# A change to a kernel

A Trainium2 kernel in raw Bass for eight cores. Each change is traced through the code before it is run; then its result is given, and at the end why.

## The inputs

From the reference program:

~~~python
D_MODEL = 1024
BATCH = 1
SEQ = 512
DEPTH = 1
HEAD_DIM = 64
MIX_WIDTH = D_MODEL
FOX_WIDTH = MIX_WIDTH // 2
NSA_WIDTH = MIX_WIDTH - FOX_WIDTH
FOX_HEADS = FOX_WIDTH // HEAD_DIM
NSA_HEADS = NSA_WIDTH // HEAD_DIM
NSA_KV_HEADS = 2
NSA_GROUP = NSA_HEADS // NSA_KV_HEADS
NSA_KV_WIDTH = NSA_KV_HEADS * HEAD_DIM
Q_BLOCK = 128
CMP_BLOCK = 32
CMP_STRIDE = 16
CMP_HIDDEN = 2 * HEAD_DIM
SLC_BLOCK = 64
N_SELECT = 16
WINDOW = 512
ROPE_THETA = 10000.0
RMS_EPS = 1e-6
SLC_RATIO = SLC_BLOCK // CMP_STRIDE
CMP_PAD_LEFT = CMP_BLOCK // CMP_STRIDE - 1
N_OVERLAP = (SLC_BLOCK + CMP_BLOCK) // CMP_STRIDE - 1
IN_SPLITS = (FOX_WIDTH, FOX_WIDTH, FOX_WIDTH, FOX_HEADS, FOX_WIDTH,
             NSA_WIDTH, NSA_KV_WIDTH, NSA_KV_WIDTH, NSA_KV_WIDTH, NSA_KV_WIDTH,
             NSA_KV_WIDTH, NSA_KV_WIDTH, 3 * NSA_HEADS, NSA_WIDTH)
IN_WIDTH = 4 * FOX_WIDTH + FOX_HEADS + 2 * NSA_WIDTH + 6 * NSA_KV_WIDTH + 3 * NSA_HEADS
kernel_name = 'hybrid_fox_nsa_block'
def setup_inputs(seed: int = 0) -> dict:
    key = jax.random.key(seed)
    ks = jax.random.split(key, 16)
    f32 = jnp.float32
    def nrm(k, shape, fan_in):
        return jax.random.normal(k, shape, f32) * (fan_in ** -0.5)
    flat = CMP_BLOCK * HEAD_DIM
    return {
        'x': jax.random.normal(ks[0], (BATCH, SEQ, D_MODEL), f32),
        'c': jax.random.normal(ks[1], (BATCH, D_MODEL), f32),
        'g_pre': 1.0 + 0.05 * jax.random.normal(ks[2], (DEPTH, D_MODEL), f32),
        'g_post': 1.0 + 0.05 * jax.random.normal(ks[3], (DEPTH, D_MODEL), f32),
        'w_ada': nrm(ks[4], (DEPTH, D_MODEL, 3 * D_MODEL), D_MODEL),
        'b_ada': 0.01 * jax.random.normal(ks[5], (DEPTH, 3 * D_MODEL), f32),
        'w_in': nrm(ks[6], (DEPTH, D_MODEL, IN_WIDTH), D_MODEL),
        'b_forget': jax.random.uniform(ks[7], (DEPTH, FOX_HEADS), f32, 3.0, 6.0),
        'w_cmp_k1': nrm(ks[8], (DEPTH, flat, CMP_HIDDEN), flat),
        'w_cmp_k2': nrm(ks[9], (DEPTH, CMP_HIDDEN, HEAD_DIM), CMP_HIDDEN),
        'w_cmp_v1': nrm(ks[10], (DEPTH, flat, CMP_HIDDEN), flat),
        'w_cmp_v2': nrm(ks[11], (DEPTH, CMP_HIDDEN, HEAD_DIM), CMP_HIDDEN),
        'pe_cmp_k': 0.1 * jax.random.normal(ks[12], (DEPTH, CMP_BLOCK, HEAD_DIM), f32),
        'pe_cmp_v': 0.1 * jax.random.normal(ks[13], (DEPTH, CMP_BLOCK, HEAD_DIM), f32),
        'w_out': nrm(ks[14], (DEPTH, MIX_WIDTH, D_MODEL), MIX_WIDTH),
    }
def setup_inputs(seed=0):
    import zlib
    import numpy as np
    out = dict(_drawn_inputs(seed))
    spreads = {}
    factors = {'b_ada': 4.216, 'pe_cmp_k': 8.0, 'pe_cmp_v': 3.267}
    for name, (base, spread) in spreads.items():
        noise = np.random.default_rng([zlib.crc32(name.encode()), seed]).standard_normal(out[name].shape)
        drawn = base * np.exp(spread * noise) if base else spread * noise
        out[name] = jnp.asarray(drawn.astype(out[name].dtype))
    for name, factor in factors.items():
        out[name] = (out[name] * factor).astype(out[name].dtype)
    return out
~~~

## The kernel

This version passes the check below. Parts that the changes do not touch are left out, as marked.

~~~python
from contextlib import ExitStack
import concourse.bass as bass
from concourse import mybir
F32 = mybir.dt.float32
R32 = mybir.dt.float32r
ALU = mybir.AluOpType
ACT = mybir.ActivationFunctionType
AX_X = mybir.AxisListType.X
NCORES = 8
P = 128
SEQ = 512
DM = 1024
HD = 64
OWN = SEQ // NCORES
NT = SEQ // P
KD = DM // P
FOX_W = DM // 2
FOX_H = FOX_W // HD
NSA_H = FOX_H
NPAIR = FOX_H // 2
KV_W = 2 * HD
CMP_BLOCK, CMP_STRIDE = 32, 16
NCMP = (SEQ - CMP_BLOCK) // CMP_STRIDE + 1
NC = NCMP + 1
KC = CMP_BLOCK * HD // P
XW = SEQ + OWN
EPS = 1e-6
NEG = -1.0e30
QSCALE = HD ** -0.5
C_FQ, C_FK, C_FV, C_FF = 0, FOX_W, 2 * FOX_W, 3 * FOX_W
C_FZ = C_FF + FOX_H
C_NQ = C_FZ + FOX_W
C_KC = C_NQ + FOX_W
C_VC, C_KS, C_VS, C_KW, C_VW = (C_KC + i * KV_W for i in range(1, 6))
C_NG = C_KC + 6 * KV_W
C_NZ = C_NG + 3 * NSA_H
V_C, V_GPRE, V_BSHIFT, V_BSCALE, V_PEK, V_PEV, V_END = 0, 8, 16, 24, 32, 64, 96
K_ID, K_PAIR, K_CMASK, K_END = 0, P, 2 * P, 2 * P + NC
T_KC, T_KS, T_KW, T_VC, T_FK0, T_FK1 = range(6)
W6 = 6 * P
VN_W = 2 * KV_W + FOX_H
W2ND = 2 * P + VN_W
UNITS = []
# ... lines 44 to 50 left out
UNIT = {u: n for n, u in enumerate(UNITS)}
WIDTH = dict(ada=1024, w6=W6, wq=1024, w2nd=W2ND, w1k=1024, w1v=1024, fv=FOX_W, gate=1024, wz=1024, wo=1024)
NRAW = 11
SPLIT = [u for u in UNITS if u[0] in ("w6", "w2nd", "fv")]
SPLITN = {u: n for n, u in enumerate(SPLIT)}
NSPLIT = 4
XPARTS = ((0, 2), (2, 4), (4, 6), (6, 7), (7, 8))
XPIECE = (0, 0, 1, 1, 2, 2, 3, 4)
INST = [(i, b) for i in range(NPAIR) for b in range(2)] + [(j, None) for j in range(NPAIR)]
NI = len(INST)
N_NSA = 2 * NPAIR
def landed(u):
    return 16 * (UNIT[u] // NRAW + 1)
def core_program(nc, d):
    with ExitStack() as ctx:
        def sb(name, shape, dt=F32, scope=None):
            return (scope or ctx).enter_context(nc.sbuf_tensor(name, shape, dt))
        def sem(name):
            return ctx.enter_context(nc.semaphore(name))
        bank = [ctx.enter_context(nc.psum_tensor(f"bank{i}", [P, 512], F32)) for i in range(8)]
        ADA_BANK, MISC_BANK = bank[6], bank[7]
        Q_BANK, NG_BANK, Z_BANK = bank[6], bank[7], bank[7]
        S_BANK, PT_BANK, ON_BANK = bank[4:6], bank[6], bank[7]
        OF_BANK, YT_BANK, G_BANK, OUT_BANK = (bank[0], bank[3]), bank[1], bank[1], bank[2]
# ... lines 75 to 88 left out
        mask_n = sb("mask_n", [P, SEQ], R32)
        mask_f = sb("mask_f", [P, SEQ], R32)
        selm_r = sb("selm_r", [P, NPAIR + 1, P], R32)
        kon = sb("kon", [P, K_END])
        ones = sb("ones", [P, P])
        vecT = sb("vecT", [P, V_END])
        cs = sb("cs", [P, 2, SEQ])
# ... lines 96 to 104 left out
        gates = sb("gates", [P, 12])
# ... lines 106 to 133 left out
        with ExitStack() as mid:
            t_swap = sb("t_swap", [P, 3, SEQ], F32, mid)
            k32 = sb("k32", [P, 3, SEQ], F32, mid)
            B = sb("B", [P, 2, KC, 2, NCMP], F32, mid)
# ... lines 138 to 149 left out
        ctx.enter_context(nc.sbuf_tensor("region", [P, 7680], F32))
        with ExitStack() as ffs:
            mask_raw = sb("mask_raw", [P, SEQ], F32, ffs)
            selm_raw = sb("selm_raw", [P, NPAIR + 1, P], F32, ffs)
# ... lines 154 to 156 left out
        cols_in, kon_in, cs_in, small_in, mask_in, rows_in, xres_in, ng_in = (sem(n) for n in (
            "cols_in", "kon_in", "cs_in", "small_in", "mask_in", "rows_in", "xres_in", "ng_in"))
        x_in = [sem(f"x_in{i}") for i in range(len(XPARTS))]
        fills_done, consts_done = sem("fills_done"), sem("consts_done")
# ... lines 161 to 165 left out
        h_hi_done, own_done, h_cut = sem("h_hi_done"), sem("own_done"), sem("h_cut")
        hi_done, split_done, split_used = sem("hi_done"), sem("split_done"), sem("split_used")
        acc_ready, acc_copied, fk_lo_done = sem("acc_ready"), sem("acc_copied"), sem("fk_lo_done")
        fk_ready, fk_hi_done = sem("fk_ready"), sem("fk_hi_done")
        swapped, cos_done = sem("swapped"), sem("cos_done")
        sin_done, k32_done, nk_hi_done, nk_done = (sem(n) for n in ("sin_done", "k32_done", "nk_hi_done", "nk_done"))
        q_used, ng_ready, ng_tanh, gates_done = (sem(n) for n in ("q_used", "ng_ready", "ng_tanh", "gates_done"))
        qfox_done, qnsa_done, qT_ready, q_hi_done, q_cut = (sem(n) for n in (
            "qfox_done", "qnsa_done", "qT_ready", "q_hi_done", "q_cut"))
        b_done, hid_mid, hid_rows, hid_copied, hid_ready, hid_tanh, hid_done, hid4_done = (sem(n) for n in (
            "b_done", "hid_mid", "hid_rows", "hid_copied", "hid_ready", "hid_tanh", "hid_done", "hid4_done"))
        kc2_ready, kcb_hi_done, kcb_done, vc2_ready, vcz_done = (sem(n) for n in (
            "kc2_ready", "kcb_hi_done", "kcb_done", "vc2_ready", "vcz_done"))
        vn_ready, vn_act, vn_dve, fv_ready, fv_act, fv_dve = (sem(n) for n in (
            "vn_ready", "vn_act", "vn_dve", "fv_ready", "fv_act", "fv_dve"))
        ffT_ready, ff_abs, ff_e, ff_ln, ff_cum, ff_hi, ff_hi0, ff_lo = (sem(n) for n in (
            "ffT_ready", "ff_abs", "ff_e", "ff_ln", "ff_cum", "ff_hi", "ff_hi0", "ff_lo"))
        sc_ready, c_masked, c_shift, c_exp, c_prob, pcT_ready, pcT_copied = (sem(n) for n in (
            "sc_ready", "c_masked", "c_shift", "c_exp", "c_prob", "pcT_ready", "pcT_copied"))
        s_ready, max_done, exp_done, p_ready, pt_ready, pt_copied, pv_done = (sem(n) for n in (
# ... lines 186 to 198 left out
            released["wz", _k] = (z_used, _k + 1)
        for _w, kind in enumerate(("w1k", "w1v")):
            released[kind, 0] = (hid_mid, _w + 1)
            released[kind, 1] = (hid_rows, _w + 1)
        for u in SPLIT:
            released[u] = (split_done, SPLITN[u] + 1)
        def wait_split_slot(eng, n):
            if n >= NSPLIT:
                eng.wait_ge(split_used, n - NSPLIT + 1)
        block = ctx.enter_context(nc.Block())
        @block.sync
        def _(sp):
            for i, (k0, k1) in enumerate(XPARTS):
                sp.dma_start(xT[:, k0:k1, :], d["xT"][:, k0:k1, :]).then_inc(x_in[i], 16)
            sp.dma_start(kon[:, :], d["consts"]).then_inc(kon_in, 16)
            for n, u in enumerate(UNITS):
                if n >= NRAW:
                    sp.wait_ge(*released[UNITS[n - NRAW]])
                kind, i = u
                w = WIDTH[kind]
                sp.dma_start(raw[:, n % NRAW, 0:w], d[kind][i]).then_inc(raw_landed[n % NRAW], 16)
                if u == ("w6", 5):
                    sp.dma_start(cs[:, :, :], d["rope_k"]).then_inc(cs_in, 16)
                    sp.dma_start(csq[:, :, :], d["rope_q"]).then_inc(cs_in, 16)
                if u == ("w6", 6):
                    sp.dma_start(wng[:, :, :], d["w_ng"]).then_inc(ng_in, 16)
                    sp.dma_start(w2k[:, 0, :], d["w2k"]).then_inc(small_in, 16)
                    sp.dma_start(w2k[:, 1, :], d["w2k"]).then_inc(small_in, 16)
                    sp.dma_start(w2v[:, :], d["w2v"]).then_inc(small_in, 16)
                    sp.dma_start(bf[:, :], d["b_forget"]).then_inc(small_in, 16)
                if u == ("wq", 4):
                    sp.dma_start(mask_raw[:, :], d["mask"]).then_inc(mask_in, 16)
                    sp.dma_start(selm_raw[:, :, :], d["selm"]).then_inc(mask_in, 16)
                if u == ("gate", 7):
                    sp.dma_start(rows[:, :, :], d["rows"]).then_inc(rows_in, 16)
                    sp.dma_start(xres[:, :], d["x_own"]).then_inc(xres_in, 16)
            sp.wait_ge(o_done, 1)
            sp.dma_start(d["out"], o_sb[:, :]).then_inc(stored, 16)
            sp.wait_ge(stored, 16)
        @block.gpsimd
        def _(pool):
            def link(ins):
                link.n += 1
                ins.then_inc(pool_own, 1)
                pool.wait_ge(pool_own, link.n)
            link.n = 0
            pool.memset(ones[:, :], 1.0).then_inc(fills_done, 1)
            pool.memset(mhalf[:, :], -0.5).then_inc(fills_done, 1)
            pool.memset(q_bd[:, :, :], 0.0).then_inc(fills_done, 1)
            pool.memset(vcz[:, :, :, :], 0.0).then_inc(fills_done, 1)
            pool.memset(hid[:, :, :], 0.0).then_inc(fills_done, 1)
            pool.memset(hsum[:, :], 0.0).then_inc(fills_done, 1)
            pool.wait_ge(fills_done, 2)
            pool.wait_ge(var_done, 3)
            pool.tensor_tensor(rstd_col[:, :], var[:, :], mhalf[:, :], ALU.pow).then_inc(root_done, 1)
            def low(n):
                u = SPLIT[n]
                w = WIDTH[u[0]]
                pool.wait_ge(hi_done, n + 1)
                s = n % NSPLIT
                pool.tensor_tensor(w_lo[:, s, 0:w], raw[:, UNIT[u] % NRAW, 0:w], w_hi[:, s, 0:w].bitcast(F32),
                                   ALU.subtract).then_inc(split_done, 1)
            def sine(i):
                pool.wait_ge(cs_in, 32)
                pool.wait_ge(swapped, 4 * i + 4)
                pool.tensor_tensor(t_swap[:, i, :], t_swap[:, i, :], cs[:, 1, :], ALU.mult).then_inc(sin_done, 1)
            for n in range(KD + 2):
                low(n)
            for i in range(3):
                sine(i)
            for n in range(KD + 2, len(SPLIT)):
                low(n)
            pool.wait_ge(ovar_done, 1)
            pool.tensor_tensor(rstd_o[:, :], ssq[:, 1:2], mhalf[:, 0:1], ALU.pow).then_inc(orstd_done, 1)
        @block.scalar
        def _(act):
            act.dma_start(vecT[:, :], d["vec_cols"]).then_inc(cols_in, 16)
            act.wait_ge(cols_in, 16)
            act.activation(silc[:, 1, :], vecT[:, V_C:V_C + KD], ACT.Tanh, scale=0.5).then_inc(tanhc_done, 1)
            for k in range(KD):
                act.wait_ge(x_in[XPIECE[k]], 16)
# ... lines 280 to 283 left out
            def high(n):
                u = SPLIT[n]
                w = WIDTH[u[0]]
                act.wait_ge(raw_landed[UNIT[u] % NRAW], landed(u))
                wait_split_slot(act, n)
                act.activation(w_hi[:, n % NSPLIT, 0:w], raw[:, UNIT[u] % NRAW, 0:w], ACT.Copy).then_inc(hi_done, 1)
            for c in range(KD):
# ... lines 291 to 293 left out
                   .then_inc(h_hi_done, 1)
                if c == 0:
                    act.wait_ge(xo_done, 1)
                    act.activation(rstd[:, 0:SEQ], bank[1][:, :], ACT.Copy).then_inc(rstd_done, 1)
                    act.activation(rstd[:, SEQ:XW], bank[2][:, 0:OWN], ACT.Copy).then_inc(rstd_done, 1)
                act.activation(h_own[:, c, :], xT[:, c, SEQ:XW], ACT.Identity, bias=shift[:, c:c + 1])\
                   .then_inc(own_done, 1)
            high(8)
            high(9)
            for i in (T_KC, T_KS, T_KW):
                act.wait_ge(acc_ready, i + 1)
                for q in range(4):
                    act.activation(t_swap[32 * q:32 * q + 32, i, :], bank[i][32 * (q ^ 1):32 * (q ^ 1) + 32, :], ACT.Copy)\
                       .then_inc(swapped, 1)
            for j in range(2):
                if j == 0:
                    act.wait_ge(acc_ready, T_FK0 + 1)
                else:
                    act.wait_ge(split_used, KD)
                act.activation(fk_hi[:, j, :], bank[T_FK0 + j][:, :], ACT.Copy).then_inc(acc_copied, 1)
            act.wait_ge(ng_ready, 1)
            for h in range(2):
                act.activation(gates[HD * h:HD * h + HD, :], NG_BANK[0:OWN, 12 * h:12 * h + 12], ACT.Tanh, scale=0.5)\
                   .then_inc(ng_tanh, 1)
            def q_high(half):
                act.wait_ge(qT_ready, half + 1)
                act.activation(q_hi[:, 4 * half:4 * half + 4, :].rearrange("p j e -> p (j e)"),
                               bank[6 + half][:, :], ACT.Copy).then_inc(q_hi_done, 1)
            def nk_high(b):
                act.wait_ge(k32_done, b + 2)
                act.activation(nk_hi[:, b, :], k32[:, T_KS + b, :], ACT.Copy).then_inc(nk_hi_done, 1)
            def hid_copy(which):
                act.wait_ge(hid_rows, which + 1)
                for h in range(2):
                    r = slice(HD * h, HD * h + 2 * NCMP)
                    act.activation(hsum[r, :], bank[7][r, 0:P], ACT.Copy).then_inc(hid_copied, 1)
            def hid_act(which):
                act.wait_ge(hid_ready, which + 1)
                if which:
                    act.wait_ge(kc2_ready, 1)
                act.activation(hid[:, :, 0:NCMP], bank[7][:, 0:2 * NCMP].rearrange("p (g n) -> p g n", g=2),
                               ACT.Tanh, scale=0.5).then_inc(hid_tanh, 1)
            nk_high(0)
            nk_high(1)
# ... lines 338 to 346 left out
            act.wait_ge(z_used, KD)
            act.activation(sz[:, :], Z_BANK[:, :], ACT.Tanh, scale=0.5).then_inc(z_tanh, 1)
            high(12)
            q_high(0)
# ... lines 351 to 372 left out
            for i in range(NPAIR):
                r = slice(NC * i, NC * i + NC)
                act.activation(vcz[r, i, :, :], bank[6][r, 0:P].rearrange("p (g e) -> p g e", g=2), ACT.Copy,
                               scale=0.5).then_inc(vcz_done, 1)
            act.wait_ge(c_shift, 1)
            act.activation(pc[:, :, :], pc[:, :, :], ACT.Exp).then_inc(c_exp, 1)
            def pT_copy(s):
                act.wait_ge(pt_ready, s + 1)
                if s >= 2:
                    act.wait_ge(pv_done, s - 1)
                act.activation(pT[:, s % 2, :], PT_BANK[:, :], ACT.Copy).then_inc(pt_copied, 1)
            def yT_copy(n):
                act.wait_ge(yT_ready, max(n + 1, 2))
                act.activation(yT[:, n, :], YT_BANK[:, n * P:n * P + P], ACT.Copy, scale=0.5).then_inc(yT_done, 1)
            for s in range(NI + 1):
                if s >= 1:
# ... lines 389 to 400 left out
                if s == 2:
                    act.wait_ge(ff_abs, 1)
                    act.activation(fe[:, :], fe[:, :], ACT.Exp, scale=-1.0).then_inc(ff_e, 1)
                    act.wait_ge(ff_e, 1)
                    act.activation(fe[:, :], fe[:, :], ACT.Ln, bias=1.0).then_inc(ff_ln, 1)
                if s == 4:
                    act.wait_ge(ff_cum, 1)
                    act.activation(cum_hi0[:, :], fc[:, :], ACT.Copy, scale=-1.0).then_inc(ff_hi0, 1)
                    act.activation(mask_f[HD:HD + FOX_H, :], fc[:, :], ACT.Copy, scale=-1.0).then_inc(ff_hi, 1)
                if s == N_NSA - 1:
                    for m in range(2):
# ... lines 412 to 421 left out
        def _(dve):
            def link(ins):
                link.n += 1
                ins.then_inc(dve_own, 1)
                dve.wait_ge(dve_own, link.n)
# ... lines 427 to 432 left out
            for k in range(1, KD):
                dve.wait_ge(sq_done, k + 1)
                if k >= 2:
                    dve.wait_ge(sq_added, k - 1)
                dve.tensor_tensor(ssum[:, :], ssum[:, :], sq[:, k % 2, :], ALU.add).then_inc(sq_added, 1)
            def ada_copy(c):
                dve.wait_ge(ada_ready, c + 1)
                dve.tensor_copy(ada_sb[:, :], ADA_BANK[:, 0:2 * P]).then_inc(ada_copied, 1)
# ... lines 441 to 443 left out
            dve.wait_ge(var_ready, 1)
            dve.tensor_scalar(var[:, 0:NT], bank[0][:, 0:NT], 1.0 / DM, EPS, ALU.mult, ALU.add).then_inc(var_done, 1)
            dve.tensor_scalar(var[0:OWN, NT:NT + 1], bank[0][0:OWN, NT:NT + 1], 1.0 / DM, EPS, ALU.mult, ALU.add)\
               .then_inc(var_done, 1)
# ... lines 448 to 465 left out
            def cut_h(c):
                dve.wait_ge(h_hi_done, c + 1)
                dve.scalar_tensor_tensor(h_lo[:, c, :], xT[:, c, 0:SEQ], shift[:, c:c + 1], h_hi[:, c, :].bitcast(F32),
                                         ALU.add, ALU.subtract).then_inc(h_cut, 1)
            ada_copy(0)
            for c in range(KD):
                modulate(c)
                cut_h(c)
                if c + 1 < KD:
                    ada_copy(c + 1)
            def rope_cos(i):
                dve.wait_ge(cs_in, 32)
                dve.wait_ge(swapped, 4 * i + 4)
                dve.tensor_tensor(k32[:, i, :], bank[i][:, :], cs[:, 0, :], ALU.mult).then_inc(cos_done, 1)
            def rope_sum(i):
                dve.wait_ge(sin_done, i + 1)
                dve.wait_ge(cos_done, i + 1)
                dve.tensor_tensor(k32[:, i, :], k32[:, i, :], t_swap[:, i, :], ALU.add).then_inc(k32_done, 1)
            def blocks(which):
                pe0 = (V_PEK, V_PEV)[which]
                for g in range(2):
                    rows_g = slice(HD * g, HD * g + HD)
                    for par in range(2):
                        if which == 0:
                            src = bass.AP(tensor=k32, offset=HD * g * 3 * SEQ + T_KC * SEQ + par,
                                          ap=[[3 * SEQ, HD], [2, KC], [CMP_STRIDE, NCMP]])
                        else:
                            src = bass.AP(tensor=bank[T_VC], offset=HD * g * 512 + par,
                                          ap=[[512, HD], [2, KC], [CMP_STRIDE, NCMP]])
                        pe = vecT[rows_g, pe0 + KC * par:pe0 + KC * par + KC].unsqueeze(2).to_broadcast([HD, KC, NCMP])
                        dve.tensor_tensor(B[HD * par:HD * par + HD, which, :, g, :], src, pe, ALU.add).then_inc(b_done, 1)
            for i in (T_KC, T_KS, T_KW):
                rope_cos(i)
            for j in range(2):
                dve.wait_ge(acc_copied, j + 1)
                dve.tensor_tensor(fk_lo[:, j, :], bank[T_FK0 + j][:, :], fk_hi[:, j, :].bitcast(F32), ALU.subtract)\
                   .then_inc(fk_lo_done, 1)
            for i in (T_KC, T_KS, T_KW):
                rope_sum(i)
            dve.wait_ge(acc_ready, T_VC + 1)
            blocks(1)
            dve.wait_ge(k32_done, 1)
            blocks(0)
            dve.wait_ge(ng_tanh, 2)
            dve.tensor_scalar(gates[:, :], gates[:, :], 1.0, 0.5, ALU.add, ALU.mult).then_inc(gates_done, 1)
            dve.wait_ge(qfox_done, 2)
            q3 = Q_BANK[:, 256:512].rearrange("p (j e) -> p j e", j=NPAIR)
            dve.tensor_tensor(qa[:, :, :], q3, csq[:, 0, :].unsqueeze(1).to_broadcast([P, NPAIR, HD]), ALU.mult)
            dve.tensor_tensor(qb[:, :, 0:32], q3[:, :, 32:64],
                              csq[:, 1, 0:32].unsqueeze(1).to_broadcast([P, NPAIR, 32]), ALU.mult)
            link(dve.tensor_tensor(qb[:, :, 32:64], q3[:, :, 0:32],
                                   csq[:, 1, 32:64].unsqueeze(1).to_broadcast([P, NPAIR, 32]), ALU.mult))
            for h in range(2):
                r = slice(HD * h, HD * h + HD)
                dve.tensor_tensor(q_bd[r, NPAIR:2 * NPAIR, HD * h:HD * h + HD], qa[r, :, :], qb[r, :, :], ALU.add)\
                   .then_inc(qnsa_done, 1)
            dve.wait_ge(mask_in, 32)
            dve.tensor_copy(mask_n[:, :], mask_raw[:, :]).then_inc(consts_done, 1)
            dve.tensor_copy(mask_f[:, :], mask_raw[:, :]).then_inc(consts_done, 1)
            dve.tensor_copy(selm_r[:, :, :], selm_raw[:, :, :]).then_inc(consts_done, 1)
            def nk_low(b):
                dve.wait_ge(nk_hi_done, b + 1)
                dve.tensor_tensor(nk_lo[:, b, :], k32[:, T_KS + b, :], nk_hi[:, b, :].bitcast(F32), ALU.subtract)\
                   .then_inc(nk_done, 1)
            nk_low(0)
            nk_low(1)
            dve.wait_ge(z_tanh, 1)
            dve.scalar_tensor_tensor(sz[:, :], sz[:, :], 1.0, Z_BANK[:, :], ALU.add, ALU.mult).then_inc(sz_done, 1)
            def q_low(half):
                dve.wait_ge(q_hi_done, half + 1)
                s = slice(4 * half, 4 * half + 4)
                dve.tensor_tensor(q_lo[:, s, :].rearrange("p j e -> p (j e)"),
                                  bank[6 + half][:, :],
                                  q_hi[:, s, :].rearrange("p j e -> p (j e)").bitcast(F32), ALU.subtract)\
                   .then_inc(q_cut, 1)
            def hid_dve(which):
                dve.wait_ge(hid_tanh, which + 1)
                dve.scalar_tensor_tensor(hid[:, :, 0:NCMP], hid[:, :, 0:NCMP], 1.0,
                                         bank[7][:, 0:2 * NCMP].rearrange("p (g n) -> p g n", g=2), ALU.add, ALU.mult)\
                   .then_inc(hid_done, 1)
            q_low(0)
            q_low(1)
# ... lines 548 to 553 left out
            hid_dve(1)
            dve.wait_ge(hid_done, 2)
            for g in range(2):
                dve.tensor_copy(hid4[:, g, :, :], hid[:, g, :].unsqueeze(1).to_broadcast([P, NPAIR, NC]))\
                   .then_inc(hid4_done, 1)
            for j in range(2):
                dve.wait_ge(fk_hi_done, j + 1)
# ... lines 561 to 578 left out
            def compressed_rest():
                dve.wait_ge(c_exp, 1)
                link(dve.tensor_reduce(pcs[:, 1, :], pc[:, :, :], AX_X, ALU.add))
                link(dve.tensor_scalar(pcs[:, 1, :], pcs[:, 1, :], 1e-30, None, ALU.max))
                link(dve.reciprocal(pcs[:, 2, :], pcs[:, 1, :]))
                dve.wait_ge(gates_done, 1)
                g = gates[:, :].rearrange("p (i b) -> p i b", b=3)[:, :, 0]
                link(dve.tensor_tensor(pcs[:, 2, :], pcs[:, 2, :], g, ALU.mult))
                dve.tensor_tensor(pc[:, :, :], pc[:, :, :], pcs[:, 2, :].unsqueeze(2).to_broadcast([P, NPAIR, NC]),
                                  ALU.mult).then_inc(c_prob, 1)
            def forget_logits():
                dve.wait_ge(small_in, 64)
                dve.wait_ge(ffT_ready, 1)
                link(dve.tensor_scalar(fz[:, :], bank[7][0:FOX_H, :], bf[:, 0:1], None, ALU.add))
                dve.scalar_tensor_tensor(fe[:, :], fz[:, :], -1.0, fz[:, :], ALU.mult, ALU.max).then_inc(ff_abs, 1)
            def forget_sums():
                dve.wait_ge(ff_ln, 1)
                link(dve.scalar_tensor_tensor(fz[:, :], fz[:, :], 0.0, fe[:, :], ALU.min, ALU.subtract))
                link(dve.memset(fe[:, :], 1.0))
                dve.tensor_tensor_scan(fc[:, :], fe[:, :], fz[:, :], 0.0, ALU.mult, ALU.add).then_inc(ff_cum, 1)
            def gate_add(k):
                u = ("gate", k)
                dve.wait_ge(raw_landed[UNIT[u] % NRAW], landed(u))
                src = raw[:, UNIT[u] % NRAW, :]
                if k == 0:
                    dve.tensor_scalar(gacc[:, :], src, silc[:, 0, 0:1], None, ALU.mult).then_inc(gate_acc, 1)
                    return
                dve.wait_ge(gate_acc, k)
                dve.scalar_tensor_tensor(gacc[:, :], src, silc[:, 0, k:k + 1], gacc[:, :], ALU.mult, ALU.add)\
                   .then_inc(gate_acc, 1)
            def gated(src, c0, instances, pair):
                n = NPAIR if pair == NPAIR else 2
                dve.wait_ge(pv_done, instances)
                dve.tensor_tensor(y[:, pair:pair + n, :].rearrange("p j e -> p (j e)"), src[:, c0:c0 + n * HD],
                                  sz[:, pair * HD:(pair + n) * HD], ALU.mult).then_inc(y_done, 1)
# ... lines 614 to 665 left out
        def _(pe):
            def mm3(dst, l_hi, l_lo, r_hi, r_lo, start, stop):
                pe.matmul(dst, l_hi, r_hi, start=start, stop=False)
                pe.matmul(dst, l_hi, r_lo, start=False, stop=False)
                return pe.matmul(dst, l_lo, r_hi, start=False, stop=stop)
            def wait_raw(u):
                pe.wait_ge(raw_landed[UNIT[u] % NRAW], landed(u))
                return raw[:, UNIT[u] % NRAW, :]
            def wait_split(u):
                pe.wait_ge(split_done, SPLITN[u] + 1)
                return SPLITN[u] % NSPLIT
            def spread_roots(ms):
                for m in ms:
                    pe.matmul(bank[1][:, m * P:m * P + P], rstd_col[:, m:m + 1].to_broadcast([P, P]), ident,
                              start=True, stop=True)
            def ada(c):
                pe.wait_ge(silc_done, 1)
                if c:
                    pe.wait_ge(ada_copied, c)
                for half in range(2):
                    w = wait_raw(("ada", 2 * c + half))
                    for j in range(4):
                        k = 4 * half + j
                        last = pe.matmul(ADA_BANK[32 * j:32 * j + 32, 0:2 * P], silc[:, 0, k:k + 1].to_broadcast([P, 32]),
                                         w[:, 256 * j:256 * j + 256], start=(half == 0), stop=(half == 1))
                last.then_inc(ada_ready, 1)
            def columns(c):
                pe.wait_ge(ada_copied, c + 1)
                if c:
                    pe.wait_ge(xm_done, c)
                for i in range(2):
                    last = pe.transpose(MISC_BANK[:, i * P:i * P + P], ada_sb[:, i * P:i * P + P], ident)
                last.then_inc(col_ready, 1)
            def keep_awake(n):
                pe.wait_ge(fills_done, 3)
                for _ in range(n):
                    pe.matmul(bank[5][:, 0:P], q_bd[:, 0, :], q_bd[:, 0, :], start=True, stop=True)
# ... lines 703 to 721 left out
            for c in range(KD):
                s = wait_split(("w6", c))
                pe.wait_ge(h_cut, c + 1)
                for i in range(6):
# ... lines 726 to 729 left out
                    if c == KD - 1 and i < 5:
                        last.then_inc(acc_ready, 1)
                    if c == 0 and i == 1:
                        ada(1)
# ... lines 734 to 737 left out
                last.then_inc(split_used, 1)
            pe.wait_ge(own_done, KD)
            pe.wait_ge(xm_done, KD)
            pe.wait_ge(ng_in, 16)
            for k in range(KD):
                last = pe.matmul(NG_BANK[0:OWN, 0:3 * NSA_H], h_own[:, k, :], wng[:, k, :], start=(k == 0), stop=(k == KD - 1))
            last.then_inc(ng_ready, 1)
            def own_tokens(kind, dst, used):
                for k in range(KD):
                    w = wait_raw((kind, k))
                    for h in range(2):
                        last = pe.matmul(dst[HD * h:HD * h + HD, :], h_own[:, k, :], w[:, 512 * h:512 * h + 512],
                                         start=(k == 0), stop=(k == KD - 1))
                    last.then_inc(used, 1)
            pe.wait_ge(ada_copied, KD)
            own_tokens("wq", Q_BANK, q_used)
            pe.wait_ge(ng_tanh, 2)
            own_tokens("wz", Z_BANK, z_used)
            def q_transposes(half):
                pe.wait_ge(qfox_done, 2)
                pe.wait_ge(qnsa_done, 2)
                if half:
                    pe.wait_ge(sz_done, 1)
                dst = bank[6 + half]
                for p in range(NPAIR):
                    last = pe.transpose(dst[:, p * P:p * P + P], q_bd[:, 4 * half + p, :], ident)
                last.then_inc(qT_ready, 1)
            def hidden(which):
                kind = "w1k" if which == 0 else "w1v"
                pe.wait_ge(b_done, 8)
                if which == 0:
                    pe.wait_ge(q_cut, 2)
                else:
                    pe.wait_ge(hid_done, 1)
                for kk in range(KC):
                    if kk % 8 == 0:
                        w = wait_raw((kind, kk // 8))
                    h = kk % 2
                    last = pe.matmul(bank[7][HD * h:HD * h + 2 * NCMP, 0:P],
                                     B[:, which, kk, :, :].rearrange("p g n -> p (g n)"),
                                     w[:, P * (kk % 8):P * (kk % 8) + P], start=(kk < 2), stop=(kk >= KC - 2))
                    if kk == 7:
                        last.then_inc(hid_mid, 1)
                last.then_inc(hid_rows, 1)
            def hidden_sum(which):
                pe.wait_ge(hid_copied, 2 * which + 2)
                pe.matmul(bank[7][:, 0:2 * NCMP], hsum[:, :], kon[:, K_PAIR:K_PAIR + 2 * NCMP], start=True, stop=True)\
                  .then_inc(hid_ready, 1)
            def compressed_keys():
                pe.wait_ge(small_in, 64)
                pe.wait_ge(hid_done, 1)
                pe.wait_ge(q_cut, 2)
                pe.matmul(bank[6][:, 0:2 * NC], w2k[:, :, :].rearrange("p a n -> p (a n)"),
                          hid[:, :, :].rearrange("p g n -> p (g n)"), start=True, stop=True).then_inc(kc2_ready, 1)
            def compressed_values():
                pe.wait_ge(hid4_done, 2)
                pe.wait_ge(kcb_done, 2)
                for g in range(2):
                    last = pe.matmul(bank[6][:, HD * g:HD * g + HD],
                                     hid4[:, g, :, :].rearrange("p i n -> p (i n)"), w2v[:, :],
                                     start=True, stop=True)
                last.then_inc(vc2_ready, 1)
            def value_tiles(k, s):
                for m in range(NT):
                    if k == 0 and m < T_VC:
                        pe.wait_ge(cos_done, m + 1)
                    if k == 0 and m == T_VC:
                        pe.wait_ge(b_done, 4)
                    tok = slice(m * P, m * P + P)
                    last = mm3(bank[m][:, 0:VN_W], h_hi[:, k, tok], h_lo[:, k, tok], w_hi[:, s, 2 * P:W2ND],
                               w_lo[:, s, 2 * P:W2ND], k == 0, k == KD - 1)
                    if k == KD - 1 and m < NT - 1:
                        last.then_inc(vn_ready, 1)
                return last
            def fox_key_tiles(k, s):
                for j in range(2):
                    if k == 0:
                        pe.wait_ge(fk_lo_done, j + 1)
                    w = slice(j * P, j * P + P)
                    last = mm3(bank[4 + j][:, :], w_hi[:, s, w], w_lo[:, s, w], h_hi[:, k, :], h_lo[:, k, :],
                               k == 0, k == KD - 1)
                    if k == KD - 1:
                        last.then_inc(fk_ready, 1)
                return last
# ... lines 822 to 844 left out
            def forget_transposes():
                pe.wait_ge(vn_act, 2)
                pe.wait_ge(vn_dve, 2)
                pe.wait_ge(hid_done, 2)
                for m in range(NT):
                    last = pe.transpose(bank[7][0:FOX_H, m * P:m * P + P], vnf[:, m, 2 * KV_W:VN_W], ident)
                last.then_inc(ffT_ready, 1)
# ... lines 852 to 857 left out
            def scores(s):
# ... lines 859 to 864 left out
                else:
                    pair, sel, mask = NPAIR + i, NPAIR, mask_n
                    k_hi, k_lo = nk_hi[:, b, :], nk_lo[:, b, :]
                    pe.wait_ge(nk_done, 2)
                    pe.wait_ge(consts_done, 3)
                if s == 1:
                    pe.wait_ge(c_masked, 1)
# ... lines 872 to 874 left out
                mm3(dst, q_hi[:, pair, :], q_lo[:, pair, :], k_hi, k_lo, True, False)
                pe.matmul(dst, selm_r[:, sel, :], mask[:, :], start=False, stop=True).then_inc(s_ready, 1)
            def transposes(s):
                pe.wait_ge(p_ready, s + 1)
                if s == 0:
                    pe.wait_ge(vcz_done, NPAIR)
                else:
                    pe.wait_ge(pt_copied, s)
                if s == 1:
                    pe.wait_ge(pcT_copied, 1)
                for kt in range(NT):
                    last = pe.transpose(PT_BANK[:, kt * P:kt * P + P], prob[:, s % 2, kt * P:kt * P + P], ident)
                last.then_inc(pt_ready, 1)
# ... lines 888 to 910 left out
            def fox_values(k):
                s = wait_split(("fv", k))
                for m in range(NT):
                    if k == 0:
                        pe.wait_ge(vn_act, 2)
                        pe.wait_ge(vn_dve, 2)
                    tok = slice(m * P, m * P + P)
                    last = mm3(bank[m][:, :], h_hi[:, k, tok], h_lo[:, k, tok], w_hi[:, s, 0:FOX_W], w_lo[:, s, 0:FOX_W],
                               k == 0, k == KD - 1)
                    if k == KD - 1 and m < NT - 1:
                        last.then_inc(fv_ready, 1)
                last.then_inc(split_used, 1)
            def gate_sum():
                pe.wait_ge(gate_acc, KD)
                pe.wait_ge(fv_act, 2)
                for h in range(2):
                    last = pe.matmul(G_BANK[HD * h:HD * h + HD, :], ones[:, 0:HD], gacc[:, 512 * h:512 * h + 512],
                                     start=True, stop=True)
                last.then_inc(g_ready, 1)
            def y_transposes(n):
                pe.wait_ge(y_done, max(n, 1))
                pe.wait_ge(gg_done, 1)
                if n >= 2:
                    pe.wait_ge(yT_done, n)
                p = (NPAIR + 2 * n) % (2 * NPAIR)
                pe.transpose(YT_BANK[:, n * P:n * P + P], y[:, p:p + 2, :].rearrange("p j e -> p (j e)"), ident)\
                  .then_inc(yT_ready, 1)
            def project(k):
                w = wait_raw(("wo", k))
                pe.wait_ge(yT_done, k // 2 + 1)
                pe.wait_ge(fv_dve, 2)
                n, a = k // 2, k % 2
                for h in range(2):
                    last = pe.matmul(OUT_BANK[HD * h:HD * h + HD, :], yT[:, n, HD * a:HD * a + HD],
                                     w[:, 512 * h:512 * h + 512], start=(k == 0), stop=(k == KD - 1))
                return last
# ... lines 947 to 979 left out
def _rope_tables(np):
    inv = (1.0 / (np.float32(10000.0) ** (np.arange(0, HD, 2, dtype=np.float32) / np.float32(HD)))).astype(np.float32)
    ang = np.arange(SEQ, dtype=np.float32)[:, None] * inv[None, :]
    return np.cos(ang).astype(np.float32), np.sin(ang).astype(np.float32)
def _core_constants(np, core):
    cos, sin = _rope_tables(np)
    own = np.arange(core * OWN, (core + 1) * OWN)
    both = np.concatenate([own, own])
    scale = np.float32(QSCALE)
# ... lines 989 to 993 left out
    kon[:, K_PAIR:K_PAIR + P] = np.tile(np.eye(OWN), (2, 2))
    n = np.arange(NC)
    seen = (n[None, :] * CMP_STRIDE + CMP_BLOCK - 1 <= both[:, None]) & (n[None, :] < NCMP)
    kon[:, K_CMASK:K_CMASK + NC] = np.where(seen, 0.0, NEG)
    return dict(rope_q=np.ascontiguousarray(csq.astype(np.float32)), mask=mask, consts=kon)
def _selectors(np):
    s = np.zeros((P, NPAIR + 1, P), np.float32)
    s[0:OWN] = np.tile(np.eye(OWN, dtype=np.float32), (1, 2))[:, None, :]
    for j in range(NPAIR):
        for a in range(2):
            s[[HD + 2 * j + a, 96 + 2 * j + a], j, HD * a:HD * a + HD] = 1.0
    return s
def kernel(**inputs):
# ... lines 1007 to 1013 left out
    def cols(*parts):
        return cont(np.concatenate([chunks(w_in[:, c0:c0 + w]) for c0, w in parts], 2))
    def paired(c_fox, c_nsa):
        order = []
        for h in range(2):
            order += [(c_fox + (2 * j + h) * HD, HD) for j in range(NPAIR)]
            order += [(c_nsa + (NPAIR * h + i) * HD, HD) for i in range(NPAIR)]
        return cols(*order)
# ... lines 1022 to 1036 left out
    positions = lambda v: np.tile(v.reshape(KC, 2, HD).transpose(2, 1, 0).reshape(HD, 2 * KC), (2, 1))
    row_pair = lambda v: np.repeat(v.reshape(2, 1, 512), OWN, 1).reshape(P, 512)
    given = dict(
# ... lines 1040 to 1049 left out
        rope_k=cont(np.stack([np.tile(cos.T, (4, 1)), np.concatenate([-sin.T, sin.T, -sin.T, sin.T])], 1)),
        selm=_selectors(np))
    maps = []
    for core in range(NCORES):
# ... lines 1054 to 1060 left out
    d = {n: nc.dram_tensor("in_" + n, v.shape, mybir.dt.from_np(v.dtype), kind="ExternalInput").ap() for n, v in maps[0].items()}
    d["out"] = nc.dram_tensor("out", (P, 512), F32, kind="ExternalOutput").ap()
# ... lines 1063 to 1067 left out
~~~

## The check

Each version is built for the chip and then run in the instruction-level simulator with its race detector on. The run must end, and the outputs must be finite and agree with the reference within bounds. A version can fail by a data race, a semaphore race, a deadlock, NaN or inf, wrong values, a read of memory that it has not written, or a refusal by the build. The simulator fills memory that was never written with NaN and refuses most reads of bytes that still belong to an earlier tile. The race detector takes semaphore waits and drains, with what follows from them, as order. Queue order serves between TensorE's matmuls and transposes, except in the row-tile case below; on another engine it does not order a compute instruction's write after an earlier compute instruction's read, whatever the distance. It also counts as data races, when nothing orders them, two engines on one PSUM bank and 32-partition quadrant, reads included; two matmuls from different row tiles of one tiling mode into one bank and quadrant; and two Pool instructions in which different Q7 cores both read or both write the same 16 partitions, the cores being counted from each operand's start partition. A wait on an engine's compute instruction covers its earlier compute instructions. Most reads of SBUF or PSUM bytes last written under another tensor's name are refused, padding included.

## Change 1, to the kernel above

~~~diff
--- before.py
+++ after.py
@@ -172,8 +172,9 @@
         q_used, ng_ready, ng_tanh, gates_done = (sem(n) for n in ("q_used", "ng_ready", "ng_tanh", "gates_done"))
         qfox_done, qnsa_done, qT_ready, q_hi_done, q_cut = (sem(n) for n in (
             "qfox_done", "qnsa_done", "qT_ready", "q_hi_done", "q_cut"))
-        b_done, hid_mid, hid_rows, hid_copied, hid_ready, hid_tanh, hid_done, hid4_done = (sem(n) for n in (
-            "b_done", "hid_mid", "hid_rows", "hid_copied", "hid_ready", "hid_tanh", "hid_done", "hid4_done"))
+        kw_sin_done, bv_done, bk_done = sem("kw_sin_done"), sem("bv_done"), sem("bk_done")
+        hid_mid, hid_rows, hid_copied, hid_ready, hid_tanh, hid_done, hid4_done = (sem(n) for n in (
+            "hid_mid", "hid_rows", "hid_copied", "hid_ready", "hid_tanh", "hid_done", "hid4_done"))
         kc2_ready, kcb_hi_done, kcb_done, vc2_ready, vcz_done = (sem(n) for n in (
             "kc2_ready", "kcb_hi_done", "kcb_done", "vc2_ready", "vcz_done"))
         vn_ready, vn_act, vn_dve, fv_ready, fv_act, fv_dve = (sem(n) for n in (
@@ -205,6 +206,21 @@
         def wait_split_slot(eng, n):
             if n >= NSPLIT:
                 eng.wait_ge(split_used, n - NSPLIT + 1)
+        def block_inputs(eng, which, done):
+            pe0 = (V_PEK, V_PEV)[which]
+            for g in range(2):
+                rows_g = slice(HD * g, HD * g + HD)
+                for par in range(2):
+                    if which == 0:
+                        src = bass.AP(tensor=k32, offset=HD * g * 3 * SEQ + T_KC * SEQ + par,
+                                      ap=[[3 * SEQ, HD], [2, KC], [CMP_STRIDE, NCMP]])
+                    else:
+                        src = bass.AP(tensor=bank[T_VC], offset=HD * g * 512 + par,
+                                      ap=[[512, HD], [2, KC], [CMP_STRIDE, NCMP]])
+                    pe = vecT[rows_g, pe0 + KC * par:pe0 + KC * par + KC].unsqueeze(2).to_broadcast([HD, KC, NCMP])
+                    eng.tensor_tensor(B[HD * par:HD * par + HD, which, :, g, :], src, pe, ALU.add).then_inc(done, 1)
+                    if which == 0:
+                        eng.wait_ge(done, 2 * g + par + 1)
         block = ctx.enter_context(nc.Block())
         @block.sync
         def _(sp):
@@ -264,8 +280,11 @@
                 pool.tensor_tensor(t_swap[:, i, :], t_swap[:, i, :], cs[:, 1, :], ALU.mult).then_inc(sin_done, 1)
             for n in range(KD + 2):
                 low(n)
-            for i in range(3):
-                sine(i)
+            sine(T_KC)
+            sine(T_KS)
+            pool.wait_ge(k32_done, 1)
+            pool.wait_ge(sin_done, 2)
+            block_inputs(pool, 0, bk_done)
             for n in range(KD + 2, len(SPLIT)):
                 low(n)
             pool.wait_ge(ovar_done, 1)
@@ -300,7 +319,11 @@
                    .then_inc(own_done, 1)
             high(8)
             high(9)
-            for i in (T_KC, T_KS, T_KW):
+            act.wait_ge(ng_ready, 1)
+            for h in range(2):
+                act.activation(gates[HD * h:HD * h + HD, :], NG_BANK[0:OWN, 12 * h:12 * h + 12], ACT.Tanh, scale=0.5)\
+                   .then_inc(ng_tanh, 1)
+            for i in (T_KC, T_KS):
                 act.wait_ge(acc_ready, i + 1)
                 for q in range(4):
                     act.activation(t_swap[32 * q:32 * q + 32, i, :], bank[i][32 * (q ^ 1):32 * (q ^ 1) + 32, :], ACT.Copy)\
@@ -311,10 +334,6 @@
                 else:
                     act.wait_ge(split_used, KD)
                 act.activation(fk_hi[:, j, :], bank[T_FK0 + j][:, :], ACT.Copy).then_inc(acc_copied, 1)
-            act.wait_ge(ng_ready, 1)
-            for h in range(2):
-                act.activation(gates[HD * h:HD * h + HD, :], NG_BANK[0:OWN, 12 * h:12 * h + 12], ACT.Tanh, scale=0.5)\
-                   .then_inc(ng_tanh, 1)
             def q_high(half):
                 act.wait_ge(qT_ready, half + 1)
                 act.activation(q_hi[:, 4 * half:4 * half + 4, :].rearrange("p j e -> p (j e)"),
@@ -481,31 +500,30 @@
                 dve.wait_ge(sin_done, i + 1)
                 dve.wait_ge(cos_done, i + 1)
                 dve.tensor_tensor(k32[:, i, :], k32[:, i, :], t_swap[:, i, :], ALU.add).then_inc(k32_done, 1)
-            def blocks(which):
-                pe0 = (V_PEK, V_PEV)[which]
-                for g in range(2):
-                    rows_g = slice(HD * g, HD * g + HD)
-                    for par in range(2):
-                        if which == 0:
-                            src = bass.AP(tensor=k32, offset=HD * g * 3 * SEQ + T_KC * SEQ + par,
-                                          ap=[[3 * SEQ, HD], [2, KC], [CMP_STRIDE, NCMP]])
-                        else:
-                            src = bass.AP(tensor=bank[T_VC], offset=HD * g * 512 + par,
-                                          ap=[[512, HD], [2, KC], [CMP_STRIDE, NCMP]])
-                        pe = vecT[rows_g, pe0 + KC * par:pe0 + KC * par + KC].unsqueeze(2).to_broadcast([HD, KC, NCMP])
-                        dve.tensor_tensor(B[HD * par:HD * par + HD, which, :, g, :], src, pe, ALU.add).then_inc(b_done, 1)
-            for i in (T_KC, T_KS, T_KW):
-                rope_cos(i)
+            dve.wait_ge(mask_in, 32)
+            dve.tensor_copy(mask_n[:, :], mask_raw[:, :]).then_inc(consts_done, 1)
+            dve.tensor_copy(mask_f[:, :], mask_raw[:, :]).then_inc(consts_done, 1)
+            dve.tensor_copy(selm_r[:, :, :], selm_raw[:, :, :]).then_inc(consts_done, 1)
+            dve.wait_ge(own_done, KD)
+            dve.wait_ge(cs_in, 32)
+            dve.wait_ge(acc_ready, T_KW + 1)
+            for q in range(4):
+                r, r0 = slice(32 * q, 32 * q + 32), slice(32 * (q ^ 1), 32 * (q ^ 1) + 32)
+                dve.scalar_tensor_tensor(t_swap[r, T_KW, :], bank[T_KW][r0, :], -1.0, cs[r0, 1, :], ALU.mult, ALU.mult)\
+                   .then_inc(kw_sin_done, 1)
+            dve.tensor_tensor(k32[:, T_KW, :], bank[T_KW][:, :], cs[:, 0, :], ALU.mult).then_inc(kw_sin_done, 1)
+            dve.wait_ge(acc_ready, T_VC + 1)
+            block_inputs(dve, 1, bv_done)
+            rope_cos(T_KC)
+            rope_sum(T_KC)
+            rope_cos(T_KS)
+            rope_sum(T_KS)
+            dve.wait_ge(kw_sin_done, 5)
+            dve.tensor_tensor(k32[:, T_KW, :], k32[:, T_KW, :], t_swap[:, T_KW, :], ALU.add).then_inc(k32_done, 1)
             for j in range(2):
                 dve.wait_ge(acc_copied, j + 1)
                 dve.tensor_tensor(fk_lo[:, j, :], bank[T_FK0 + j][:, :], fk_hi[:, j, :].bitcast(F32), ALU.subtract)\
                    .then_inc(fk_lo_done, 1)
-            for i in (T_KC, T_KS, T_KW):
-                rope_sum(i)
-            dve.wait_ge(acc_ready, T_VC + 1)
-            blocks(1)
-            dve.wait_ge(k32_done, 1)
-            blocks(0)
             dve.wait_ge(ng_tanh, 2)
             dve.tensor_scalar(gates[:, :], gates[:, :], 1.0, 0.5, ALU.add, ALU.mult).then_inc(gates_done, 1)
             dve.wait_ge(qfox_done, 2)
@@ -519,10 +537,6 @@
                 r = slice(HD * h, HD * h + HD)
                 dve.tensor_tensor(q_bd[r, NPAIR:2 * NPAIR, HD * h:HD * h + HD], qa[r, :, :], qb[r, :, :], ALU.add)\
                    .then_inc(qnsa_done, 1)
-            dve.wait_ge(mask_in, 32)
-            dve.tensor_copy(mask_n[:, :], mask_raw[:, :]).then_inc(consts_done, 1)
-            dve.tensor_copy(mask_f[:, :], mask_raw[:, :]).then_inc(consts_done, 1)
-            dve.tensor_copy(selm_r[:, :, :], selm_raw[:, :, :]).then_inc(consts_done, 1)
             def nk_low(b):
                 dve.wait_ge(nk_hi_done, b + 1)
                 dve.tensor_tensor(nk_lo[:, b, :], k32[:, T_KS + b, :], nk_hi[:, b, :].bitcast(F32), ALU.subtract)\
@@ -764,7 +778,8 @@
                 last.then_inc(qT_ready, 1)
             def hidden(which):
                 kind = "w1k" if which == 0 else "w1v"
-                pe.wait_ge(b_done, 8)
+                pe.wait_ge(bk_done, 4)
+                pe.wait_ge(bv_done, 4)
                 if which == 0:
                     pe.wait_ge(q_cut, 2)
                 else:
@@ -799,10 +814,12 @@
                 last.then_inc(vc2_ready, 1)
             def value_tiles(k, s):
                 for m in range(NT):
-                    if k == 0 and m < T_VC:
+                    if k == 0 and m < T_KW:
                         pe.wait_ge(cos_done, m + 1)
+                    if k == 0 and m == T_KW:
+                        pe.wait_ge(kw_sin_done, 5)
                     if k == 0 and m == T_VC:
-                        pe.wait_ge(b_done, 4)
+                        pe.wait_ge(bv_done, 4)
                     tok = slice(m * P, m * P + P)
                     last = mm3(bank[m][:, 0:VN_W], h_hi[:, k, tok], h_lo[:, k, tok], w_hi[:, s, 2 * P:W2ND],
                                w_lo[:, s, 2 * P:W2ND], k == 0, k == KD - 1)
~~~

### Trace

1. The diff, hunk by hunk.
 - Semaphores: `b_done` goes; `kw_sin_done`, `bv_done` and `bk_done` come.
 - `block_inputs(eng, which, done)` is a shared builder that writes `B`. With `which == 0` it waits after each instruction.
 - Pool: `sine(T_KW)` is dropped. Waits `k32_done` 1 and `sin_done` 2 are added, then four key block adds into `B[:, 0]`.
 - ACT: the `ng_ready`/`ng_tanh` block moves ahead of the swaps, and the swaps now cover T_KC and T_KS only.
 - DVE: mask copies move up. T_KW's sine and cosine products are done on DVE, then the value blocks, rope 0, rope 1, the T_KW sum, and `fk_lo` last.
 - PE: `hidden` waits `bk_done` 4 and `bv_done` 4. `value_tiles` waits `cos_done` for banks 0 and 1, `kw_sin_done` 5 for bank 2 and `bv_done` 4 for bank 3.

2. Values of the T_KW sine. The old form was t_swap[q] = bank[q^1] * cs[q, 1]. The new form is `bank[T_KW][r0, :], -1.0, cs[r0, 1, :], ALU.mult, ALU.mult`, that is -bank[q^1] * cs[q^1, 1]. `rope_k` stacks `[-sin.T, sin.T, -sin.T, sin.T]`, so cs[q^1, 1] = -cs[q, 1] for q = 0 (rows 0-31 from 32-63), 1, 2 and 3. The products are equal, since negation is exact. The cosine table is the same in all four quadrants.

3. Legality of that instruction. One tensor input is in PSUM and one in SBUF, both starting at 32*(q^1). The output starts at another quadrant in SBUF with 32 partitions. The Trainium skill's hang needs two SBUF tensor inputs in different quadrants, and there is only one here. The limit of one PSUM tensor input is kept.

4. Counts for T_KW. Four sine products and one cosine product give `kw_sin_done` 5. `dve.wait_ge(kw_sin_done, 5)` precedes the in-place sum, so the same-engine read-after-write is covered. The sum is the third `k32_done` increment. `nk_high(b)` waits b+2: 2 for T_KS and 3 for T_KW, both in the new order.

5. Counts for T_KC and T_KS. ACT gives `swapped` 4, then 8. Pool `sine(0)` waits 4 and `sine(1)` waits 8. `rope_cos` gives `cos_done` 1 and 2; `rope_sum(i)` waits `sin_done` and `cos_done` i+1. `k32_done` 1 therefore means k32[T_KC] is complete, which is what Pool waits for.

6. PSUM banks. Does PE overwrite bank 2 too early? `if k == 0 and m == T_KW: pe.wait_ge(kw_sin_done, 5)` covers all five DVE reads, and ACT no longer reads bank 2. Banks 0 and 1: `cos_done` m+1 follows DVE's wait on `swapped` 4m+4, so ACT's reads are done too, and ACT and DVE never meet there. Bank 3: `bv_done` 4 covers the four DVE reads. DVE starts on bank 2 at `acc_ready` 3, when PE is at most on banks 3 to 5. No collision.

7. Pool's key blocks: operands. k32, vecT and B are all SBUF fp32, and `which == 0` never touches the bank. Largest element index is 1 + 2*15 + 16*30 = 511, inside the 512-wide T_KC row. Shapes are [64, 16, 31] for all three. Both inputs start at HD*g. With par != g the output starts at the other half; the check counts cores from each operand's start partition.

8. Do different Q7 cores meet? `sine(T_KS)` covers 128 partitions, so partitions 64-79 belong to core 4. A block with g = 1 reads from 64 with core 0. `pool.wait_ge(sin_done, 2)` separates the blocks from the sines and the lows before them. Trips: (g, par) = (0,0) wait 1, (0,1) wait 2, (1,0) wait 3, (1,1) wait 4. Each instruction is finished before the next, and wait 4 precedes `low(10)`. This hazard, named by the check for two Pool instructions, closes.

9. Is vecT landed for Pool, which has no `cols_in` wait? `k32_done` 1 follows DVE's wait on `swapped`, whose ACT instructions follow `act.wait_ge(cols_in, 16)`. For DVE's value blocks the order comes from `own_done` 8, which is also ACT after that wait. Ordered.

10. Memory shared with earlier tensors. t_swap, k32 and B sit in scope `mid`, and what shares their bytes is left out. The old T_KW write of t_swap sat on ACT behind its own reads of xT. The new one has `dve.wait_ge(own_done, KD)`, covering ACT's normalising reads, and `acc_ready` 3, before which PE waited `h_cut` 8, covering DVE's own last cuts. Value blocks now write B at `acc_ready` 4 instead of after `split_used` 8. The PE matmuls still running read w_hi, w_lo, h_hi and h_lo, which later products need, so they do not share B's bytes.

11. After the blocks: is a later tensor put over k32 while Pool still reads it? `hidden(0)` waits `bk_done` 4, so anything following the hidden layer is ordered. A writer between `nk_done` and `hidden` would not be; the allocations are left out, and no printed line shows one.

12. Early mask copies. mask_n, mask_f and selm_r live in the outer scope, and ACT's write of mask_f rows 64-71 follows `ff_cum`, later than the copies. Reads of mask_raw move earlier, so later reuse of those bytes is only better ordered. `consts_done` still reaches 3.

13. Can `dve.wait_ge(mask_in, 32)` close a cycle? SP issues the mask after ("wq", 4), having waited for the release of the unit 11 places earlier. DVE gives `k32_done` 1 only after the mask, and Pool's `low(10)`, releasing w2nd 2, waits for that. A cycle needs w2nd 2 at least 11 places ahead of wq 4. The UNITS order is left out. Between them could lie w2nd 3-7 and wq 0-3, nine units, so the distance is at most 10 unless units consumed later (wz, w1k) are placed earlier. PE calls `own_tokens("wq")` before wz, so that is unlikely. The ada and w6 releases need only `ada_*`, `h_cut` and `low(0..7)`, all before the new wait. No cycle appears.

14. ACT's earlier `ng_ready` wait. PE reaches NG after the w6 loop, with `own_done` 8, `xm_done` 8 and `ng_in` 16. ACT has given `own_done` and `high(0..9)` by then; DVE gave `xm_done` before its mask wait; `ng_in` is loaded after w6 6. None depends on `swapped`. PE's wz waits `ng_tanh` 2, which now comes sooner.

15. Rest of the chain. DVE waits `sin_done` 1 and 2, which Pool gives before blocking on `k32_done`. ACT's fk_hi copies precede `nk_high`, and DVE's `fk_lo` follows `k32_done` 3, needing only `acc_copied`. `high(10)` and later feed `low(10)` after `bk_done` 4, which needs DVE's `k32_done` 1 and Pool's own `sin_done` 2, behind ACT's `swapped` 8. `fox_key_tiles` still waits `fk_lo_done`. No loop.

16. Every new count has one producing engine, so no wait can be met by different increments. The riskiest access is Pool's key block with shifted cores, closed by `eng.wait_ge(done, 2 * g + par + 1)` and `pool.wait_ge(sin_done, 2)`. The remaining doubt is in the unseen allocation and UNITS lines. The forecast is that the version passes.

Verdict before the run: it passes the check (chance of passing: 82 in 100).

### Result

The version passed the check. It also gave the right result on a Trainium2 chip.

## Why change 1 passed

A near version failed with a data race:

~~~text
RaceCondition: Serialization hazard (Pool instruction with Q7 core 4 writing SBUF partitions 64-79 then Pool instruction with Q7 core 0 writing SBUF partitions 64-79): the earlier instruction is Pool instruction #24 and engine Pool is only synchronized with Pool instructions through #23 when the current instruction issues; two Q7 cores both reading, or both writing, the same 16 SBUF partitions at the same time can corrupt data and hang the Pool engine (seen on trn2 hardware). Make the Pool engine wait for the earlier instruction's completion before it issues the current one.
Earlier instruction:
[cut]
~~~

From that version to this one:

~~~diff
--- before.py
+++ after.py
@@ -220,4 +220,6 @@
                     pe = vecT[rows_g, pe0 + KC * par:pe0 + KC * par + KC].unsqueeze(2).to_broadcast([HD, KC, NCMP])
                     eng.tensor_tensor(B[HD * par:HD * par + HD, which, :, g, :], src, pe, ALU.add).then_inc(done, 1)
+                    if which == 0:
+                        eng.wait_ge(done, 2 * g + par + 1)
         block = ctx.enter_context(nc.Block())
         @block.sync
@@ -282,4 +284,5 @@
             sine(T_KS)
             pool.wait_ge(k32_done, 1)
+            pool.wait_ge(sin_done, 2)
             block_inputs(pool, 0, bk_done)
             for n in range(KD + 2, len(SPLIT)):
~~~

The weak place is the move of the key-block adds from DVE to Pool. In `block_inputs(pool, 0, bk_done)` each output starts at `HD * par` and each `k32` and `vecT` input at `HD * g`, with 64 partitions. In a Pool compute instruction the Q7 cores are counted from each operand's start partition, so partitions 64-79 belong to core 0 when an operand starts at 64, and to core 4 when it starts at 0. The second Pool sine, `sine(T_KS)`, starts at 0 on 128 partitions.

`eng.wait_ge(done, 2 * g + par + 1)` waits for 1, 2, 3 and 4, so each add is finished before the next Pool instruction, `low(10)` included. `pool.wait_ge(sin_done, 2)` finishes the second sine before the first add. `k32_done` 1 stands for the first sine only, through `rope_sum(T_KC)`.

The near version lacks both waits. Its message names core 4 writing partitions 64-79, then core 0 writing them, with Pool synchronised only through the instruction before the earlier one. That fits `sine(T_KS)` writing `t_swap`, then the add with g = 0, par = 1, whose output starts at 64. The message's operands are cut, but the printed Pool code leaves no earlier pair: only the 128-partition instructions write partitions 64-79 with core 4, only the adds with par = 1 write them with core 0, the one with g = 0 first, and `k32_done` 1 already covers everything up to the first sine. The rule is in the message; the Trainium skill adds that consecutive Pool instructions are no barrier between cores.

The trace in hindsight. The forecast was right. Steps 7 and 8 decided it: operands starting at 0 or 64, waits 1 to 4 on `bk_done`, and `sin_done` 2. Step 8 puts the g = 1 reads from 64 on core 0, which is true; writes with par = 1 clash in the same way, and the same waits cover them. Step 6 is false in one clause: `acc_ready` 3 is a lower bound, so when DVE starts on bank 2, after its mask wait, PE may be past banks 3 to 5; what keeps PE off bank 2 is its own wait for `kw_sin_done` 5, which the step also names, so its conclusion stands. Steps 10, 11 and 13 rested on left-out allocation and `UNITS` lines; the pass settles the overlap and cycle doubts for the simulator, and the chip run gave the right result.

To carry over. When partition-shifted work moves to Pool, count the Q7 cores from each operand's start partition and, where different cores both read or both write the same 16 partitions, check that a completion wait or an explicit drain stands between the two instructions, be the other one the Pool instruction before, one of its own, or the next one.
